# A change to a kernel

A Trainium2 kernel in raw Bass. Each change is traced through the code before it is run; then its result is given, and at the end why.

## The inputs

From the reference program:

~~~python
D_MODEL = 1024
BATCH = 1
SEQ = 512
DEPTH = 1
RWKV_HEADS = 8
RWKV_HEAD = 64
RWKV_W = RWKV_HEADS * RWKV_HEAD
DIFF_HEADS = 4
DIFF_QK = 64
DIFF_V = 2 * DIFF_QK
DIFF_W = DIFF_HEADS * DIFF_V
MIX_W = RWKV_W + DIFF_W
DECAY_LORA = 64
ICLR_LORA = 64
GATE_LORA = 160
RWKV_COLS = [RWKV_W, RWKV_W, RWKV_W, DECAY_LORA, ICLR_LORA, GATE_LORA]
SHIFT_COLS = sum(RWKV_COLS)
DIFF_COLS = [DIFF_HEADS * 2 * DIFF_QK, DIFF_HEADS * 2 * DIFF_QK, DIFF_W]
PROJ_W = SHIFT_COLS + sum(DIFF_COLS)
D_FF = 2816
FFN_RES = 0.5
Q_BLOCK = 128
NORM_EPS = 1e-6
GN_EPS = 64e-5
SUBLN_EPS = 1e-5
_first_inputs = first_inputs
_narrow_inputs = first_inputs
GRID_W = 64
CTX_LEN = 256
D_CONV = 1024
CONV_WIDTH = 31
N_HEADS = 8
QK_NOPE = 128
QK_ROPE = 64
V_DIM = 128
Q_LORA = 384
KV_LORA = 256
ROPE_THETA = 10000.0
ATTN_SCALE = (QK_NOPE + QK_ROPE) ** -0.5
D_FF_2 = ((8 * D_MODEL // 3 + 255) // 256) * 256
EPS = 1e-6
_OFF_Q = 2 * D_CONV
_OFF_KV = _OFF_Q + Q_LORA
_OFF_KR = _OFF_KV + KV_LORA
def setup_inputs(seed=0):
    out = dict(first_inputs(seed))
    for name, value in second_inputs(seed + 1).items():
        if name != "x":
            out[name + "_2"] = value
    for name, value in third_inputs(seed + 2).items():
        if name != "x":
            out[name + "_3"] = value
    return out
def setup_inputs(seed=0):
    import zlib
    import numpy as np
    out = dict(_drawn_inputs(seed))
    spreads = {}
    factors = {'g_q_2': 3.362,
     'g_kv_2': 3.874,
     'ln1_g_3': 2.697,
     'p_3': 5.81,
     'ln1_b_3': 6.504,
     'ple_gate_w_3': 8.0,
     'ple_proj_w_3': 5.798}
    for name, (base, spread) in spreads.items():
        noise = np.random.default_rng([zlib.crc32(name.encode()), seed]).standard_normal(out[name].shape)
        drawn = base * np.exp(spread * noise) if base else spread * noise
        out[name] = __import__('jax').numpy.asarray(drawn.astype(out[name].dtype))
    for name, factor in factors.items():
        out[name] = (out[name] * factor).astype(out[name].dtype)
    return out
~~~

## The kernel

This version passes the check below. Parts that the changes do not touch are left out, as marked.

~~~python
import itertools
from contextlib import ExitStack, contextmanager
import concourse.bass as bass
from concourse import mybir
F32 = mybir.dt.float32
F32R = mybir.dt.float32r
ALU = mybir.AluOpType
ACT = mybir.ActivationFunctionType
AX = mybir.AxisListType
P = 128
SEQ = 512
TT = SEQ // P
CTX = 256
KEYS = CTX + SEQ
D = 1024
DT = D // P
RAW = 3
SPLIT = 3
# ... lines 19 to 30 left out
POOLS = (2, 4, 8, 16)
# ... lines 32 to 40 left out
]
VEC = {}
NVEC = 0
for _name, _n in VEC_COLS:
# ... lines 45 to 51 stand in the diff
STACK = 16512
PERSISTENT = (STACK + 4 * (3 * RAW * CHUNK + NVEC + len(MATS) * P + 4 + 2 * DT + 48 + 16 + DT * SEQ) + 95) // 32 * 32
SEM_SETS = (200, 224)
MACRO_SETS = (104, 152)
# ... lines 56 to 58 left out
def stage(nc, *names):
    first = SEM_SETS[_uses[0] % 2]
    _uses[0] += 1
    with ExitStack() as ctx:
        sems = [ctx.enter_context(nc.semaphore(n, first + i)) for i, n in enumerate(names)]
        with nc.Block() as block:
            yield (block, *sems)
        nc.gpsimd.sem_clear(range(first, first + len(names)))
class Macro:
# ... lines 68 to 94 left out
def bcast_mid(ap, n):
    return ap.rearrange("p (a m) -> p a m", a=1).broadcast_to([ap.shape[0], n, ap.shape[1]])
# ... lines 97 to 120 left out
def linear(k, n, unroll, entries, evac_act, evac_dve, banks=4, sems=(), pool=None, credits=()):
    g0 = k.chunk
    k.chunk += n
    with stage(k.nc, "acc_free", *sems) as (block, acc_free, *more):
        S = Kit()
        S.acc_free = acc_free
        S.more = more
        @block.sync
        def _(sp):
            for c in range(g0, g0 + n):
                next_load(k, sp, c)
        @block.scalar
        def _(act):
            for i in range(n):
                next_hi(k, act, g0 + i)
                evac_act(act, i // unroll, i % unroll, S)
        @block.vector
        def _(dve):
            dve.sem_inc(acc_free, banks)
            for name, first in credits:
                dve.sem_inc(more[sems.index(name)], first)
            for i in range(n):
                next_lo(k, dve, g0 + i)
                evac_dve(dve, i // unroll, i % unroll, S)
        if pool is not None:
            @block.gpsimd
            def _(gp):
                pool(gp, S)
# ... lines 149 to 169 left out
def dense(k, n_out, kt, h, evac_act, evac_dve, sems=(), banks=4, pool=None, credits=()):
# ... lines 171 to 180 left out
        def at(eng, j, b, S):
            if b % per == per - 1:
                fl = b // per
                evac(eng, j * tiles + fl, j * (tiles // 2) + fl // 2, fl % banks, S)
        return at
    linear(k, n_out * per, unroll, entries, wrap(evac_act), wrap(evac_dve), banks, sems, pool,
# ... lines 187 to 189 left out
class Background:
    def __init__(self, k, ctx, n, h, banks, evac_act, evac_dve, first=104):
        self.k, self.n, self.h, self.banks = k, n, h, banks
        self.evac_act, self.evac_dve = evac_act, evac_dve
        self.g0, self.at = k.chunk, 0
        k.chunk += n
        self.left, self.passed = (ctx.enter_context(k.nc.semaphore(name, first + i))
                                  for i, name in enumerate(("background_left", "background_passed")))
    def gaps(self, *counts):
        out = []
        for c in counts:
            end = min(8 * self.n, self.at + c)
            out.append(range(self.at, end))
            self.at = end
        return out
# ... lines 205 to 208 left out
    def sp(self, sp, gaps):
        for gap in gaps:
            for i in self.ended(gap):
                next_load(self.k, sp, self.g0 + i)
    def pe(self, pe, gap):
        for s in gap:
            i, t = s // 8, s % 8
            if t == 0:
                pe.wait_ge(self.k.split_ready, self.g0 + i + 1)
                if i >= len(self.banks):
                    pe.wait_ge(self.left, i - len(self.banks) + 1)
# ... lines 220 to 223 left out
    def act(self, act, gap):
        for i in self.ended(gap):
            next_hi(self.k, act, self.g0 + i)
            self.evac_act(act, i, self)
    def dve(self, dve, gap):
        for i in self.ended(gap):
            next_lo(self.k, dve, self.g0 + i)
            self.evac_dve(dve, i, self)
class Idle:
    def gaps(self, *counts):
        return [range(0)] * len(counts)
    def sp(self, sp, gaps):
        pass
    def pe(self, pe, gap):
        pass
    def act(self, act, gap):
        pass
    def dve(self, dve, gap):
        pass
# ... lines 243 to 246 left out
def norm(k, src, nt, n, width, eps, gain, dst, shift=None, center=False, scale_x=None):
    split = isinstance(dst, tuple)
    names = ("sq_ready", "sq_used", "sum_ready", "log_ready", "rstd_ready", "mean_ready", "centred",
             "scaled", "shifted", "hi_ready", "lo_ready")
    with ExitStack() as ctx:
        sq = ctx.enter_context(k.nc.sbuf_tensor(k.name("sq"), [P, 2, n], F32))
        val = ctx.enter_context(k.nc.sbuf_tensor(k.name("val"), [P, 2, n], F32))
# ... lines 254 to 317 left out
def swiglu(k, h, mid):
    with ExitStack() as ctx:
        sg = ctx.enter_context(k.nc.sbuf_tensor(k.name("sg"), [P, 2, SEQ], F32))
# ... lines 321 to 342 left out
        def _(dve):
            dve.scalar_tensor_tensor(dst[:, :, :], y[:, :, :], half, dst[:, :, :],
                                     ALU.mult, ALU.add).then_inc(added, 1)
# ... lines 346 to 348 left out
        def _(act):
            for t in range(nt):
                act.activation(dst[0][:, t0 + t, :], src[:, t, :], ACT.Copy).then_inc(hi_ready, 1)
        @block.vector
        def _(dve):
            for t in range(nt):
                dve.wait_ge(hi_ready, t + 1)
                dve.tensor_tensor(dst[1][:, t0 + t, :], src[:, t, :], dst[0][:, t0 + t, :].bitcast(F32),
                                  ALU.subtract).then_inc(lo_ready, 1)
# ... lines 358 to 368 left out
class Feed:
    def __init__(self, k, m, x, gain, h, sq, tmp, rs, bank):
        self.k, self.x, self.gain, self.h, self.sq, self.tmp, self.rs = k, x, gain, h, sq, tmp, rs
        self.bank = bank
        self.hi, self.lo, self.sq_ready = m.sem("feed_hi"), m.sem("feed_lo"), m.sem("feed_sq_ready")
        self.sq_used, self.logged, self.rs_ready = m.sem("feed_sq_used"), m.sem("feed_log"), m.sem("feed_rs")
# ... lines 375 to 384 left out
        act.activation(self.rs, self.tmp, ACT.Exp, scale=-0.5).then_inc(self.rs_ready, 1)
# ... lines 386 to 406 left out
class Factor:
    def __init__(self, k, m, x, sq, tmp, rs, bank, eps=1e-6):
        self.k, self.x, self.sq, self.tmp, self.rs, self.bank, self.eps = k, x, sq, tmp, rs, bank, eps
        self.sq_ready, self.sq_used = m.sem("factor_sq_ready"), m.sem("factor_sq_used")
        self.logged, self.rs_ready = m.sem("factor_log"), m.sem("factor_rs")
# ... lines 412 to 420 left out
        act.activation(self.rs, self.tmp, ACT.Exp, scale=-0.5).then_inc(self.rs_ready, 1)
    pe_square = Feed.pe_square
class Copies:
    def __init__(self, k, m, tiles, h):
        self.k, self.tiles, self.h = k, tiles, h
        self.hi, self.lo = m.sem("copy_hi"), m.sem("copy_lo")
# ... lines 427 to 443 left out
    def __init__(self, k, m, feed, mid, sg, up):
        self.k, self.feed, self.mid, self.sg, self.up = k, feed, mid, sg, up
        self.g0 = k.chunk
        k.chunk += 2 * FFT
        self.gated, self.silu, self.upped = m.sem("gated"), m.sem("silu_ready"), m.sem("upped")
        self.prod, self.mid_hi, self.mid_lo = m.sem("prod_ready"), m.sem("mid_hi"), m.sem("mid_lo")
    def sp(self, sp):
        for i in range(2 * FFT):
            next_load(self.k, sp, self.g0 + i)
# ... lines 453 to 496 left out
    def __init__(self, k, m, tiles, rows, ring, free):
        self.k, self.tiles, self.rows, self.ring, self.free = k, tiles, rows, ring, free
        self.c_landed, self.c_ready, self.used = m.sem("c_landed"), m.sem("c_ready"), m.sem("mod_used")
        self.landed = [m.sem("mod_landed0"), m.sem("mod_landed1")]
# ... lines 501 to 507 left out
    def sp(self, sp, i):
        if i == 0:
            sp.wait_ge(self.k.chunk_done, self.free)
            sp.dma_start(self.rows, self.k.c_rows).then_inc(self.c_landed, 16)
            self.load(sp, 0)
            self.load(sp, 1)
        elif i >= 3:
            self.load(sp, i - 1)
    def act(self, act):
        act.wait_ge(self.c_landed, 16)
        act.activation(self.rows, self.rows, ACT.Silu).then_inc(self.c_ready, 1)
# ... lines 519 to 536 left out
    def __init__(self, k, m, kt, src, gain, x, y, sq, acc, tmp, a, bank, lead=None, src_ready=None,
                 free=(), mod=None):
        self.k, self.kt, self.src, self.gain, self.x, self.y = k, kt, src, gain, x, y
        self.sq, self.acc, self.tmp, self.a, self.bank = sq, acc, tmp, a, bank
# ... lines 541 to 547 left out
    def sp(self, sp):
        for i in range(DT * self.per):
            next_load(self.k, sp, self.g0 + i)
            if self.mod:
                self.mod.sp(sp, i)
# ... lines 553 to 581 left out
        last = DT * self.per - 1
# ... lines 583 to 604 left out
        act.activation(self.a, self.tmp, ACT.Exp, scale=-0.5).then_inc(self.a_ready, 1)
# ... lines 606 to 614 left out
    def dve(self, dve):
        for i in range(DT * self.per):
            next_lo(self.k, dve, self.g0 + i)
            if self.mod:
                self.mod.dve(dve, i)
            if i % self.per == 0 and i:
                self.dve_sum(dve, i // self.per - 1)
# ... lines 622 to 636 left out
    def __init__(self, k, m, feed, rw, pj, late, rest):
        self.k, self.feed, self.rw, self.pj, self.late, self.rest = k, feed, rw, pj, late, rest
        self.g0 = k.chunk
        k.chunk += SHIFTED
        self.left, self.late_ready, self.mixed = m.sem("left_bank"), m.sem("late_ready"), m.sem("mixed")
    def sp(self, sp):
        for i in range(SHIFTED):
            next_load(self.k, sp, self.g0 + i)
# ... lines 645 to 679 left out
def fold(k, l):
    return k.mats[:, MAT["fold0"] + l // 2, 64 * (l % 2):64 * (l % 2) + 64]
def invert(k, at, xt, tmp, bg=Idle(), slices=(0, 0), pairs=4):
    nc = k.nc
    with ExitStack() as ctx:
        block, m0_ready, masked, t_done, t_copied, x_done, x_added, xt_added, xt_begun = ctx.enter_context(stage(
            nc, "m0_ready", "masked", "t_done", "t_copied", "x_done", "x_added", "xt_added", "xt_begun"))
        width = 64 * pairs
        split = lambda ap: ap.rearrange("p (a n) -> p a n", a=pairs)
        x, t, m = ([tmp[:, 2 * i + g, 0:width] for g in range(2)] for i in range(3))
        eye = k.mats[:, MAT["eye"], 0:64]
        tx, out = [k.ps[:, g, 0:width] for g in range(2)], [k.ps[:, 2 + g, 0:width] for g in range(2)]
        blocks = [(slice(64 * b, 64 * b + 64), slice(64 * p, 64 * p + 64)) for p in range(pairs) for b in range(2)]
        levels = 6
        gaps = bg.gaps(*slices * (levels - 1))
        @block.sync
        def _(sp):
            bg.sp(sp, gaps)
# ... lines 698 to 766 left out
def transpose_tiles(k, pairs):
    with stage(k.nc, "turned", "copied") as (block, turned, copied):
        jobs = [(src, dst, T) for src, dst in pairs for T in range(TT)]
# ... lines 770 to 779 left out
        def _(act):
            for n, (src, dst, T) in enumerate(jobs):
                act.wait_ge(turned, n + 1)
                act.activation(dst[:, T, :], k.ps[:, n % 4, :], ACT.Copy).then_inc(copied, 1)
# ... lines 784 to 797 left out
        def _(pe):
            pe.wait_ge(prod, 2)
            pe.matmul(k.ps[:, 4, 0:2], mat(k, "ones"), lam[:, 0:2], start=True, stop=True).then_inc(summed, 1)
            for T in range(TT):
                for c in range(4):
                    mm = pe.transpose(k.ps[:, T, c * P:(c + 1) * P], v[:, c, T * P:(T + 1) * P], mat(k, "ident"))
                mm.then_inc(turned, 1)
        @block.scalar
        def _(act):
            act.wait_ge(summed, 1)
            act.activation(lam[:, 2:4], k.ps[:, 4, 0:2], ACT.Exp).then_inc(exped, 1)
            for T in range(TT):
                act.wait_ge(turned, T + 1)
                act.activation(vt[:, T, :], k.ps[:, T, :], ACT.Copy).then_inc(copied, 1)
class DiffAttention:
    JOBS = [(h, i) for h in range(4) for i in range(TT)]
    STEPS = 2 * len(JOBS) + 2
    def __init__(self, k, ctx, q, kk, vt, yd, s, pt, st, neg_lam):
        self.k, self.q, self.kk, self.vt, self.yd = k, q, kk, vt, yd
        self.s, self.pt, self.st, self.neg_lam = s, pt, st, neg_lam
        self.at = 0
# ... lines 819 to 823 left out
    def gaps(self, *counts):
        out = []
        for c in counts:
            end = min(self.STEPS, self.at + c)
            out.append(range(self.at, end))
            self.at = end
        return out
    def sp(self, sp, gaps):
        pass
    def pe(self, pe, gap):
        k, jobs = self.k, self.JOBS
        for step in gap:
            n = step // 2
            if step % 2 == 0:
# ... lines 838 to 846 left out
                if n < len(jobs):
                    h, i = jobs[n]
                    w = (i + 1) * P
                    if n:
                        pe.wait_ge(self.masked, 2 * n)
# ... lines 852 to 865 left out
    def dve(self, dve, gap):
        k, s, st = self.k, self.s, self.st
        for step in gap:
# ... lines 869 to 872 left out
            if step % 2 == 0:
# ... lines 874 to 876 left out
                for c in range(2):
# ... lines 878 to 880 left out
                    dve.tensor_tensor(s[:, e, w - P:w], k.ps[:, 4 + c, w - P:w], mat(k, "after"),
                                      ALU.add).then_inc(self.masked, 1)
                for c in range(2):
                    e = 2 * (n % 2) + c
                    dve.wait_ge(self.masked, 2 * n + c + 1)
# ... lines 886 to 905 left out
    def act(self, act, gap):
        k, jobs, s, st = self.k, self.JOBS, self.s, self.st
        for step in gap:
# ... lines 909 to 929 left out
def rwkv_prepare(k, rw, v_tok, sig, iclr, kk, sq, th, lora, pc, w65, i65, p65, q65, one65, lora_d, bg):
    wa, r, key, v = rw[:, 0, :], rw[:, 3:7, :], rw[:, 7:11, :], rw[:, 11:15, :]
    ch = lambda ap: ap.rearrange("p (a n) -> p a n", n=64)
    flat = lambda t: t[:, :, :].rearrange("p a n -> p (a n)")
    gaps = bg.gaps(12, 24, 24, 9, 9, 9, 9)
    names = ("loaded", "turned", "v_kept", "tanh_ready", "up_done", "sig_ready", "kk_ready", "sq_ready", "sum_ready",
             "clamped", "log_ready", "inv_ready", "kk_done", "init")
    more = ("w_ready", "iw_ready", "p_ready", "ip_ready", "t1", "key_ready", "rk_ready", "bonus", "b1", "done")
    with ExitStack() as ctx:
# ... lines 939 to 944 left out
        def _(sp):
            sp.dma_start(lora[:, :], lora_d).then_inc(loaded, 16)
            bg.sp(sp, gaps)
        @block.tensor
        def _(pe):
# ... lines 950 to 956 left out
            pe.wait_ge(v_kept, TT)
# ... lines 958 to 978 left out
        def _(act):
            act.activation(th[:, :], wa[0:64, :], ACT.Tanh).then_inc(tanh_ready, 1)
            for T in range(TT):
                act.wait_ge(turned, T + 1)
                act.activation(v_tok[:, T, :], k.ps[:, T, :], ACT.Copy).then_inc(v_kept, 1)
# ... lines 984 to 1009 left out
        def _(dve):
            for c in range(4):
                dve.tensor_scalar(kk[:, c, :], key[:, c, :], col(k, "k_k", c), None, ALU.mult).then_inc(kk_ready, 1)
# ... lines 1013 to 1028 left out
            for c in range(4):
# ... lines 1030 to 1033 left out
                dve.scalar_tensor_tensor(key[:, c, :], sq[:, c, :], 1.0, key[:, c, :], ALU.add,
# ... lines 1035 to 1037 left out
                dve.scalar_tensor_tensor(sq[:, c, :], r[:, c, :], col(k, "r_k", c), key[:, c, :],
# ... lines 1039 to 1052 left out
                dve.tensor_tensor(ch(r[:, c, :]), ch(r[:, c, :]), p65[:, :, 1:65], ALU.mult).then_inc(done, 1)
                dve.tensor_copy(pc[:, c, :], p65[:, :, 64:65].rearrange("p a n -> p (a n)")).then_inc(done, 1)
                dve.wait_ge(ip_ready, c + 1)
                dve.tensor_tensor(ch(iclr[:, c, :]), ch(iclr[:, c, :]), q65[:, :, 1:65], ALU.mult).then_inc(done, 1)
                dve.tensor_tensor(ch(key[:, c, :]), ch(key[:, c, :]), q65[:, :, 1:65], ALU.mult).then_inc(done, 1)
# ... lines 1058 to 1100 stand in the diff
                    dve.wait_ge(v_ready, n - 1)
# ... lines 1102 to 1123 stand in the diff
    r, gate, bonus, out = rw[:, 3:7, :], rw[:, 7:11, :], rw[:, 11:15, :], rw[:, 3:7, :]
    with macro(nc, first=104, counted=False) as m:
        (zeroed, as_ready, r0_ready, u_done, u_ready, s_done, sum_ready, s_ready, y_done, y_half, y_ready,
         loaded, sig_ready, squared, bank_full, bank_left, diff_log, diff_rs, biased,
# ... lines 1128 to 1132 left out
        block = m.block
        AS, U = (0, 5), (1, 6)
        def rows(j):
            return slice(64 * (j % 2), 64 * (j % 2) + 64)
        def cols(f):
            return slice(256 * f, 256 * f + 256)
        def head(h):
            return h // 2, slice(64 * (h % 2), 64 * (h % 2) + 64), slice(h * 64, h * 64 + 64)
        def beside(pe, j):
# ... lines 1142 to 1155 left out
        def _(sp):
            sp.dma_start(g_up[:, :, :], g_up_d.rearrange("p (a n) -> p a n", a=2)).then_inc(loaded, 16)
            sp.wait_ge(loaded, 16)
        @block.gpsimd
        def _(gp):
            for c in range(4):
                gp.tensor_tensor(sq_d[:, c, :], yd[:, c, :], yd[:, c, :], ALU.mult).then_inc(squared, 1)
        @block.tensor
        def _(pe):
            for j in range(8):
                tp, T, tk = rows(j), j // 2, slice(64 * j, 64 * j + 64)
                S = s2[:, j % 2, :, :]
# ... lines 1168 to 1184 left out
                if j < 7:
                    for h in range(8):
                        c, hp, hc = head(h)
                        pe.matmul(k.ps[hp, 2, c * 64:c * 64 + 64], k_tok[tp, T, hc], v_tok[tp, T, hc],
                                  start=h < 2, stop=False, skip_group_check=True)
                    for h in range(8):
                        c, hp, hc = head(h)
# ... lines 1192 to 1204 left out
                for h in range(8):
                    c, hp, hc = head(h)
# ... lines 1207 to 1219 left out
        def _(act):
# ... lines 1221 to 1227 left out
            for j in range(8):
# ... lines 1229 to 1234 left out
                if j == 0:
                    act.activation(rw[:, 1, :], rw[:, 1, :], ACT.Sigmoid).then_inc(sig_ready, 1)
                    act.activation(rw[0:32, 2, :], rw[0:32, 2, :], ACT.Sigmoid).then_inc(sig_ready, 1)
# ... lines 1238 to 1256 left out
        def _(dve):
# ... lines 1258 to 1276 left out
            for j in range(8):
# ... lines 1278 to 1290 left out
                for q in range(2):
                    hp, o = slice(64 * q, 64 * q + 64), slice(64 * q, 64 * q + 64)
                    if j:
                        dve.wait_ge(s_ready, 2 * j - 1 + q)
                    dve.tensor_tensor(tmp[hp, :, :], k.ps[hp, 2, 0:256].rearrange("p (a n) -> p a n", n=64),
                                      s2[hp, j % 2, :, o], ALU.add).then_inc(sum_ready, 1)
                for q in range(2):
                    hp, o = slice(64 * q, 64 * q + 64), slice(64 * q, 64 * q + 64)
# ... lines 1299 to 1326 left out
def mixer(k, rw, qkv, yd, bg, rs, lora_d, g_up_d):
    nc = k.nc
    q, kk_d, v_d = qkv[:, 0:4, :], qkv[:, 4:8, :], qkv[:, 8:12, :]
    four = lambda name, kb: at(k, name, kb, [P, 4, SEQ])
    v_tok, sig, b_t, a_t, sq = (four(n, kb) for n, kb in (
        ("v_tok", 30), ("sig", 94), ("b_t", 102), ("a_t", 110), ("sq", 118)))
    lora, th, pc = at(k, "lora", 130.5, [P, 512]), at(k, "th", 132.5, [64, SEQ]), at(k, "pc", 134.5, [P, 4, 8])
    w65, i65, p65, q65, one65 = (at(k, n, kb, [P, 8, 65]) for n, kb in (
        ("w65", 138), ("i65", 140.0625), ("p65", 142.125), ("q65", 126), ("one65", 128.0625)))
    rwkv_prepare(k, rw, v_tok, sig, b_t, a_t, sq, th, lora, pc, w65, i65, p65, q65, one65, lora_d, bg)
    assert bg.at == 8 * bg.n
# ... lines 1338 to 1351 stand in the diff
    g_up = at(k, "g_up", 138, [P, 2, 512])
    transpose_tiles(k, [(b_t, b_tok), (rw[:, 7:11, :], k_tok)])
    rwkv_scan_and_finish(k, rw, a_t, pc, v_tok, b_tok, k_tok, xt, arb, rv, y, yd, lam, g_up, g_up_d,
                         at(k, "state", 70, [P, 2, 4, P]), at(k, "r0", 74, [P, 512]), at(k, "u", 76, [P, 512]),
                         at(k, "sum", 78, [P, 4, 64]), four("sq_d", 102), four("lg_y", 54), four("sq_y", 62),
                         four("yg", 86))
def at(k, name, kb, shape, dtype=F32):
    return k.nc.alloc_sbuf_tensor_at(k.name(name), shape, dtype, offset=k.arena + int(kb * 1024))
def parts(k, name, kb, n):
    return at(k, name + "_hi", kb, [P, n, SEQ], F32R), at(k, name + "_lo", kb + 2 * n, [P, n, SEQ], F32R)
def block_rings(k):
    sg, up, sq = (at(k, n, kb, [P, 2, SEQ]) for n, kb in (("sg", 120), ("up", 124), ("sq", 128)))
    acc, a, rs = (at(k, n, kb, [P, SEQ]) for n, kb in (("acc", 132), ("a", 134), ("rs", 136)))
    return sg, up, sq, acc[:, :], a[:, :], rs[:, :]
def first_feed_forward(k, x, vecs, mats, x_t, rw, hm):
# ... lines 1367 to 1374 left out
    with macro(nc) as m:
# ... lines 1376 to 1386 left out
        def _(sp):
# ... lines 1388 to 1393 left out
            sp.dma_start(k.mats[:, 0:2, :], ms[:, 0:2, :]).then_inc(ones_in, 16)
# ... lines 1395 to 1397 left out
            sp.dma_start(k.mats[:, 2:, :], ms[:, 2:, :]).then_inc(mats_in, 16)
# ... lines 1399 to 1406 left out
        def _(gp):
            for i, e in enumerate((1e-6, 64e-5, 1e-5, 10.397207708399179)):
                gp.memset(k.epsb[:, i:i + 1], e).then_inc(eps_made, 1)
# ... lines 1410 to 1451 left out
        def _(pe):
            pe.wait_ge(ones_in, 16)
            glu.pe(pe)
            down.pe(pe)
            proj.pe(pe)
# ... lines 1457 to 1477 left out
        def _(sp):
            mixed.sp(sp)
            glu.sp(sp)
            down.sp(sp)
# ... lines 1482 to 1512 left out
        def _(pe):
            mixed.pe(pe)
            glu.pe(pe)
            down.pe(pe)
            for t in range(DT):
                factor.pe_square(pe, t)
    return rs
def first_block(k, x, vecs, mats, x_t, lora_d, g_up_d):
    nc = k.nc
    with nc.sbuf_tensor("arena_place", [P, 144 * 256], F32), ExitStack() as ctx:
        rw, qkv, hm = at(k, "rw", 0, [P, 15, SEQ]), at(k, "qkv", 38, [P, 12, SEQ]), parts(k, "hm", 62, DT)
        rs = first_feed_forward(k, x, vecs, mats, x_t, rw, hm)
        def dve_evac(dve, i, bg):
            dve.wait_ge(k.chunk_done, bg.g0 + i + 1)
            dve.tensor_tensor(qkv[:, i, :], bg.bank(i), rs, ALU.mult).then_inc(bg.left, 1)
        bg = Background(k, ctx, 12, hm, (6, 7), nothing, dve_evac, 196)
# ... lines 1529 to 1559 left out
class Shift:
    def __init__(self, k, m, x, gain, shift, rs, val, h):
        self.k, self.x, self.gain, self.shift, self.rs, self.val, self.h = k, x, gain, shift, rs, val, h
        self.val_ready, self.hi, self.lo = m.sem("shift_val"), m.sem("shift_hi"), m.sem("shift_lo")
# ... lines 1564 to 1590 left out
        def _(sp):
            sp.dma_start(cx[:, :, :], ctx_d.rearrange("p (t n) -> p t n", n=CTX)).then_inc(landed, 16)
            for i in range(32):
                next_load(k, sp, g0 + i)
                if i == 3:
                    sp.dma_start(x_saved, x[:, :, :]).then_inc(saved, 16)
            sp.wait_ge(saved, 16)
        @m.block.gpsimd
        def _(gp):
            gp.memset(u[:, :, 0:HALO], 0.0).then_inc(zeroed, 1)
            gp.memset(u[:, :, HALO + SEQ:], 0.0).then_inc(zeroed, 1)
# ... lines 1602 to 1694 left out
    bank = lambda o: k.ps[:, ring[o % 6], :]
# ... lines 1696 to 1722 left out
        def _(sp):
            sp.dma_start(table[:, :, :], rope_d.rearrange("p (a n) -> p a n", a=2)).then_inc(table_in, 16)
            for i in range(16):
                next_load(k, sp, g0 + i)
            sp.wait_ge(table_in, 16)
# ... lines 1728 to 1962 left out
        jobs = [(h, i) for h in range(8) for i in range(TT)]
# ... lines 1964 to 2044 left out
def scaled_by(k, other, dst, more=None):
# ... lines 2046 to 2063 left out
        hc = at(k, "hc_hi", 112, [P, DT, CTX], F32R), at(k, "hc_lo", 120, [P, DT, CTX], F32R)
# ... lines 2065 to 2090 left out
    sq, rs_c, tmp = at(k, "conv_sq", 22, [P, 4, SEQ]), at(k, "conv_factor", 30, [P, SEQ]), at(k, "conv_log", 32, [P, SEQ])
# ... lines 2092 to 2103 left out
        def _(sp):
            for i in range(24):
                next_load(k, sp, g0 + i)
                if i == 0:
                    sp.wait_ge(copies.lo, DT)
                    sp.dma_start(x[:, :, :], x_saved).then_inc(x_in, 16)
            sp.wait_ge(x_in, 16)
# ... lines 2111 to 2254 left out
    sg, up, sq, acc, a, _ = block_rings(k)
# ... lines 2256 to 2272 left out
        def _(sp):
            for c in range(g0, gp0 + 4):
                next_load(k, sp, c)
        @m.block.gpsimd
        def _(gp):
            gp.wait_ge(k.chunk_done, gp0)
            gp.memset(pool_in[:, :, 0:16], 0.0).then_inc(zeroed, 1)
# ... lines 2280 to 2419 left out
        block, sq_ready, sum_ready, log_ready, rs_ready, done = ctx.enter_context(
            stage(k.nc, "sq_ready", "sum_ready", "log_ready", "rs_ready", "done"))
        gaps = bg.gaps(*[slices] * (n_tiles // 4))
        @block.sync
        def _(sp):
            bg.sp(sp, gaps)
# ... lines 2426 to 2482 left out
    steps = list(itertools.accumulate(w.bit_length() - 1 for w in POOLS))
# ... lines 2484 to 2487 left out
        zeroed, step, diff, d_hi, d_lo, pool_done, pool_left = (
            m.sem(n) for n in ("zeroed", "step", "pool_diff", "d_hi", "d_lo", "pool_done", "pool_left"))
# ... lines 2490 to 2496 left out
        def _(sp):
            for c in range(b0, b0 + 34):
                next_load(k, sp, c)
            sp.wait_ge(mixed, DT)
            sp.dma_start(mix_d, mix[:, :, :]).then_inc(mix_saved, 16)
# ... lines 2502 to 2677 left out
                dve.tensor_tensor(d[:, i, 0:16], src[:, pad:pad + 16], k.mats[:, MAT["count"], 16 * i:16 * i + 16],
                                  ALU.mult).then_inc(plus, 1)
# ... lines 2680 to 2756 left out
        gaps = bg.gaps(*slices)
        @block.sync
        def _(sp):
            bg.sp(sp, gaps)
# ... lines 2761 to 2773 left out
                gp.tensor_tensor(four(di), four(dec), bcast_mid(mat(k, "incl"), 4), ALU.mult)\
                  .then_inc(incl_ready, 1)
                gp.wait_ge(incl_ready, n + 1)
                gp.tensor_tensor(four(dec), four(dec), bcast_mid(mat(k, "strict"), 4), ALU.mult)\
# ... lines 2778 to 2839 left out
    def __init__(self, k, m, x, sq, mean, rs, eps):
        self.k, self.x, self.sq, self.mean, self.rs, self.eps = k, x, sq, mean, rs, eps
        self.mean_done, self.mean_ready, self.centred = m.sem("mean_done"), m.sem("mean_ready"), m.sem("centred")
        self.sq_ready, self.sq_used = m.sem("ln_sq_ready"), m.sem("ln_sq_used")
        self.logged, self.rs_ready = m.sem("ln_log"), m.sem("ln_rs")
    def pe_mean(self, pe, t, bank):
        mm = pe.matmul(self.k.ps[:, bank, :], mat(self.k, "ones"), self.x[:, t, :], start=t == 0, stop=t == DT - 1)
# ... lines 2847 to 2869 left out
def delta_scan_and_close(k, q, key, k_tok, v_tok, xt, attn, beta, egc, egl, o, gate, h, mix_d, p_d, out, bg, slices):
# ... lines 2871 to 2877 left out
    half = FF3T // 2
# ... lines 2879 to 2884 left out
    both = lambda b, rows: k.ps[rows, b:b + 2, :].rearrange("p a (h n) -> p (a h) n", n=P)
# ... lines 2886 to 2889 left out
    gaps = bg.gaps(*slices * 8)
# ... lines 2891 to 2897 left out
    with macro(k.nc, 150) as m:
# ... lines 2899 to 3161 left out
        def _(dve):
# ... lines 3163 to 3190 left out
            dve.wait_ge(bg.left, bg.n)
# ... lines 3192 to 3278 left out
def deltanet(k, qkv, h, pool_in, gate, mix_d, p_d, out):
    nc = k.nc
    q, key, v = qkv[:, 0:8, :], qkv[:, 8:16, :], qkv[:, 16:24, :]
    with ExitStack() as ctx:
# ... lines 3283 to 3286 left out
        def act_evac(act, i, bg):
            if i == 0:
                act.wait_ge(mix_saved, 16)
            if i < 8:
                act.activation(gate[:, i, :], bg.bank(i), ACT.Silu).then_inc(bg.left, 1)
            else:
                act.activation(bg.bank(i), bg.bank(i), ACT.Sigmoid).then_inc(bg.passed, 1)
        def dve_evac(dve, i, bg):
            if i >= 8:
                dve.wait_ge(bg.passed, i - 7)
                dve.tensor_tensor(gate[:, i - 8, :], gate[:, i - 8, :], bg.bank(i), ALU.mult).then_inc(bg.left, 1)
        k_tok, v_tok = at(k, "k_tok", 80, [P, TT, D]), at(k, "v_tok", 96, [P, TT, D])
        branches_front(k, h, qkv, pool_in, gate, k_tok, v_tok, beta, nbeta, g, egc, ekg, egl, mix_d, mix_saved)
        bg = Background(k, ctx, 16, h, (6, 7), act_evac, dve_evac)
        attn, xt = at(k, "attn", 112, [P, 8, TT, 64]), at(k, "xt", 120, [P, 8, TT, 64])
        a_t = [v[:, n // 2, 256 * (n % 2):256 * (n % 2) + 256] for n in range(4)]
# ... lines 3303 to 3318 left out
def bass_three_blocks(nc, wstream, vecs, mats, x_t, lora, g_up, c_rows, wmod, ctx_t, rope_t, p_t, out):
# ... lines 3320 to 3327 left out
    with ExitStack() as ctx:
        sb = lambda n, s, d=F32: ctx.enter_context(nc.sbuf_tensor(n, s, d))
        k.ps = ctx.enter_context(nc.psum_tensor("ps", [P, 8, 512], F32))
# ... lines 3331 to 3334 left out
        k.chunk_done, k.hi_ready, k.split_ready = (
            ctx.enter_context(nc.semaphore(n, 252 + i)) for i, n in enumerate(("chunk_done", "w_hi_ready", "w_split")))
        k.vecs = sb("vecs", [P, NVEC])
        k.mats = sb("mats", [P, len(MATS), P])
# ... lines 3339 to 3341 left out
        k.half = sb("half_gains", [P, 2 * DT])
# ... lines 3343 to 3348 left out
        with stage(nc, "stream_end") as (block, _):
            @block.sync
            def _(sp):
                last = k.chunk + SPLIT + RAW
                for s in range(RAW):
                    sp.wait_ge(k.landed[s], 16 * len(range(s, last, RAW)))
# ... lines 3355 to 3385 left out
def _matrices():
# ... lines 3387 to 3389 left out
    m = {
        "ident": i == j, "ones": np.ones((P, P)), "ones64": same,
        "strict": same & (i < j), "incl": same & (i <= j), "strictT": same & (i > j),
        "after": np.where(j > i, NEG, 0.0),
        "swap": (i ^ 16) == j,
        "count": np.ones((P, 1)) * np.concatenate(
            [1.0 / np.minimum(np.arange(1, 17), w) for w in POOLS] + [np.zeros(64)])[None, :],
# ... lines 3397 to 3402 stand in the diff
    return np.stack([np.asarray(m[n], np.float32) for n in MATS], 1).reshape(P, -1)
def _rope_table():
    import numpy as np
    d, t = np.arange(P) % 64, np.arange(SEQ)
    inv = np.float32(10000.0) ** (-np.arange(0, 32, 2, dtype=np.float32) / np.float32(32))
    pos = np.where((d < 32)[:, None], t // 64, t % 64).astype(np.float32)
    ang = pos * inv[d % 16][:, None]
    sign = np.where(d & 16, 1.0, -1.0).astype(np.float32)[:, None]
    return np.concatenate([np.cos(ang), np.sin(ang) * sign], 1).astype(np.float32)
def _stream(i, stop):
# ... lines 3413 to 3415 left out
    if stop > 1:
        w = g("w_in")
        rw, df = w[:, :1824], w[:, 1824:]
        s += _dense(np.concatenate([rw[:, 1536:1664], rw[:, 1664:1824],
                                    np.zeros((D, 96), np.float32)], 1))
        s += _dense(rw[:, :1536]) + _dense(df) + _dense(g("w_o"))
# ... lines 3422 to 3503 left out
~~~

## The check

Each version is built for the chip and then run in the instruction-level simulator with its race detector on. The run must end, and the outputs must be finite and agree with the reference within bounds. A version can fail by a data race, a semaphore race, a deadlock, NaN or inf, wrong values, a read of memory that it has not written, or a refusal by the build. The simulator fills memory that was never written with NaN and refuses most reads of bytes that still belong to an earlier tile. The race detector takes semaphore waits and drains, with what follows from them, as order. Queue order serves between TensorE's matmuls and transposes, except in the row-tile case below; on another engine it does not order a compute instruction's write after an earlier compute instruction's read, whatever the distance. It also counts as data races, when nothing orders them, two engines on one PSUM bank and 32-partition quadrant, reads included; two matmuls from different row tiles of one tiling mode into one bank and quadrant; and two Pool instructions in which different Q7 cores both read or both write the same 16 partitions, the cores being counted from each operand's start partition. A wait on an engine's compute instruction covers its earlier compute instructions. Most reads of SBUF or PSUM bytes last written under another tensor's name are refused, padding included.

## Change 1, to the kernel above

~~~diff
--- before.py
+++ after.py
@@ -45,7 +45,7 @@
     VEC[_name] = NVEC
     NVEC += _n
 MATS = ["ident", "ones", "ones64", "strict", "incl", "strictT", "after",
-        "eye", "fold0", "fold1", "fold2", "swap", "count"]
+        "eye", "fold0", "fold1", "fold2", "swap", "count", "halves"]
 MAT = {n: i for i, n in enumerate(MATS)}
 class Kit:
     pass
@@ -1058,43 +1058,155 @@
                 dve.wait_ge(bonus, c + 1)
                 dve.tensor_tensor(v[:, c, :], v[:, c, :], k.ps[:, c, :], ALU.mult).then_inc(done, 1)
                 bg.dve(dve, gaps[3 + c])
-def rwkv_matrices(k, c, rw, a_t, b_t, v_tok, at, arb, rv, y, bg, slices):
+class Inverses:
+    PAIRS, LEVELS = 4, 6
+    STEPS = 2 * LEVELS - 1
+    BLOCKS = [(slice(64 * b, 64 * b + 64), slice(64 * p, 64 * p + 64)) for p in range(PAIRS) for b in range(2)]
+    def __init__(self, k, at, xt, tmp, at_ready, sems):
+        self.k, self.at, self.xt, self.at_ready = k, at, xt, at_ready
+        (self.masked, self.t_done, self.t_copied, self.x_done, self.x_added, self.xt_added, self.xt_begun) = sems
+        self.x, self.t, self.m = ([tmp[:, 2 * i + g, :] for g in range(2)] for i in range(3))
+        self.tx, self.out = ([k.ps[:, 2 + i, 256 * g:256 * g + 256] for g in range(2)] for i in range(2))
+    def twelve(self, c, l, g):
+        return 12 * c + 2 * l + g + 1
+    def ten(self, c, l, g):
+        return 10 * c + 2 * l + g - 1
+    def added(self, c, l, g):
+        return 10 * c + 2 * l + g + 1
+    def split(self, ap):
+        return ap.rearrange("p (a n) -> p a n", a=self.PAIRS)
+    def gp(self, gp, c):
+        k, split = self.k, self.split
+        eye = k.mats[:, MAT["eye"], 0:64]
+        for l in range(self.LEVELS):
+            for g in range(2):
+                if l == 0:
+                    gp.wait_ge(self.at_ready, 8 * c + 4 * g + 4)
+                    if c:
+                        gp.wait_ge(self.t_done, self.twelve(c - 1, self.LEVELS - 1, g))
+                else:
+                    gp.wait_ge(self.t_done, self.twelve(c, l - 1, g))
+                if l == 1:
+                    gp.wait_ge(self.xt_begun, 2 * c + g + 1)
+                gp.tensor_tensor(split(self.m[g]), split(self.at(c, g)), bcast_mid(fold(k, l), self.PAIRS), ALU.mult)\
+                  .then_inc(self.masked, 1)
+                if l == 0:
+                    gp.wait_ge(self.masked, self.twelve(c, 0, g))
+                    gp.tensor_tensor(split(self.xt(c, g)), split(self.m[g]), bcast_mid(eye, self.PAIRS), ALU.add)\
+                      .then_inc(self.xt_begun, 1)
+    def pe(self, pe, c, step):
+        k, l = self.k, (step + 1) // 2
+        for g in range(2):
+            m, x, t, tx, out, xt = self.m[g], self.x[g], self.t[g], self.tx[g], self.out[g], self.xt(c, g)
+            if step == 0:
+                pe.wait_ge(self.masked, self.twelve(c, 0, g))
+                for o, r in self.BLOCKS:
+                    mm = pe.matmul(tx[o, r], m[o, r], k.mats[o, MAT["ident"], o], start=True, stop=True)
+                mm.then_inc(self.t_done, 1)
+            elif step % 2:
+                pe.wait_ge(self.masked, self.twelve(c, l, g))
+                pe.wait_ge(self.x_added, self.added(c, l - 1, g))
+                for o, r in self.BLOCKS:
+                    mm = pe.matmul(tx[o, r], m[o, r], x[o, r], start=True, stop=True)
+                mm.then_inc(self.t_done, 1)
+            else:
+                pe.wait_ge(self.t_copied, self.ten(c, l, g))
+                if l == 1:
+                    pe.wait_ge(self.xt_begun, 2 * c + g + 1)
+                    if c:
+                        pe.wait_ge(self.xt_added, self.ten(c - 1, self.LEVELS - 1, g))
+                else:
+                    pe.wait_ge(self.xt_added, self.ten(c, l - 1, g))
+                for o, r in self.BLOCKS:
+                    if l < self.LEVELS - 1:
+                        pe.matmul(tx[o, r], xt[o, r], t[o, r], start=True, stop=True)
+                    mm = pe.matmul(out[o, r], t[o, r], xt[o, r], start=True, stop=True)
+                mm.then_inc(self.x_done, 1)
+    def act(self, act, c, step):
+        if step % 2 == 0:
+            return
+        l = (step + 1) // 2
+        for g in range(2):
+            act.wait_ge(self.t_done, self.twelve(c, l, g))
+            if l > 1:
+                act.wait_ge(self.x_done, self.ten(c, l - 1, g))
+            elif c:
+                act.wait_ge(self.x_done, self.ten(c - 1, self.LEVELS - 1, g))
+            act.activation(self.t[g], self.tx[g], ACT.Copy).then_inc(self.t_copied, 1)
+    def dve(self, dve, c, step):
+        if step % 2:
+            return
+        l, split = step // 2, self.split
+        for g in range(2):
+            x, xt = self.x[g], self.xt(c, g)
+            if l == 0:
+                dve.wait_ge(self.t_done, self.twelve(c, 0, g))
+                dve.tensor_tensor(split(x), split(self.tx[g]), bcast_mid(self.k.mats[:, MAT["eye"], 0:64], self.PAIRS),
+                                  ALU.add).then_inc(self.x_added, 1)
+                continue
+            dve.wait_ge(self.x_done, self.ten(c, l, g))
+            if l < self.LEVELS - 1:
+                dve.wait_ge(self.x_added, self.added(c, l - 1, g))
+                dve.tensor_tensor(x, x, self.tx[g], ALU.add).then_inc(self.x_added, 1)
+            if l > 1:
+                dve.wait_ge(self.xt_added, self.ten(c, l - 1, g))
+            dve.tensor_tensor(xt, xt, self.out[g], ALU.add).then_inc(self.xt_added, 1)
+def rwkv_matrices_and_inverses(k, rw, a_t, b_t, v_tok, tri, arb, rv, y, xt, tmp, diff):
     r, key = rw[:, 3:7, :], rw[:, 7:11, :]
     am = rw[:, 0, :].rearrange("p (a n) -> p a n", a=2)
-    jobs = [(q, T) for q in range(2) for T in range(TT)]
+    jobs = [(c, q, T) for c in range(4) for q in range(2) for T in range(TT)]
+    last = len(jobs)
+    halves = k.mats[:, MAT["halves"], :]
     names = ("mats_ready", "am_ready", "at_ready", "arb_ready", "v_ready", "kept")
-    with stage(k.nc, *names) as (block, mats_ready, am_ready, at_ready, arb_ready, v_ready, kept):
-        gaps = bg.gaps(*slices * 4)
+    more = ("masked", "t_done", "t_copied", "x_done", "x_added", "xt_added", "xt_begun")
+    with stage(k.nc, *names, *more) as (block, mats_ready, am_ready, at_ready, arb_ready, v_ready, kept, *sems):
+        inv = Inverses(k, lambda c, g: tri[c % 2][:, g, :],
+                       lambda c, g: xt[:, 2 * c + g, :, :].rearrange("p a n -> p (a n)"), tmp, at_ready, sems)
+        beside = ((0,), (1,), (), (2,), (3,), (), (4,), (5,), (), (6,), (7,), (), (8,), (9,), (10,), ())
+        begin, middle, end = (1, 1, 1, 2, 1, 1, 1, 2), (1, 0, 1, 0, 1, 1, 0, 1), (1, 1, 1, 1, 1, 0, 1, 1, 1, 0, 1)
+        gaps = diff.gaps(*begin, *middle * 3, *end)
+        def steps(n, half):
+            return [] if n < 8 else beside[2 * (n % 8) + half]
         def products(pe, n):
-            q, T = jobs[n]
+            c, q, T = jobs[n]
             ps, hp, tk = k.ps[:, n % 2, :], slice(64 * q, 64 * q + 64), slice(T * P, T * P + P)
             if n >= 2:
-                pe.wait_ge(arb_ready, 2 * (n - 1))
-            for m, (left, right) in enumerate(((key, a_t), (key, r), (b_t, a_t), (b_t, r))):
-                mm = pe.matmul(ps[:, m * P:m * P + P], left[hp, c, tk], right[hp, c, tk],
-                               start=True, stop=True)
+                pe.wait_ge(arb_ready, n - 1)
+                pe.wait_ge(kept, 2 * (n - 1))
+            for m, right in enumerate((a_t, r)):
+                pe.matmul(ps[:, m * P:m * P + P], key[hp, c, tk], right[hp, c, tk], start=True, stop=True)
+            for m, right in enumerate((a_t, r)):
+                for b in range(2):
+                    o, tb = slice(64 * b, 64 * b + 64), slice(T * P + 64 * b, T * P + 64 * b + 64)
+                    mm = pe.matmul(ps[o, 2 * P + 64 * m:2 * P + 64 * m + 64], b_t[hp, c, tb], right[hp, c, tb],
+                                   start=True, stop=True)
             mm.then_inc(mats_ready, 1)
-        @block.sync
-        def _(sp):
-            bg.sp(sp, gaps)
+        @block.gpsimd
+        def _(gp):
+            for c in range(4):
+                inv.gp(gp, c)
         @block.tensor
         def _(pe):
             products(pe, 0)
-            for n, (q, T) in enumerate(jobs):
-                if n + 1 < 8:
+            for n, (c, q, T) in enumerate(jobs):
+                if n + 1 < last:
                     products(pe, n + 1)
-                bg.pe(pe, gaps[n])
+                for step in steps(n, 0):
+                    inv.pe(pe, c - 1, step)
+                diff.pe(pe, gaps[n])
                 hp, hc = slice(64 * q, 64 * q + 64), slice(c * P + 64 * q, c * P + 64 * q + 64)
                 pe.wait_ge(am_ready, n + 1)
-                if n >= 2:
-                    pe.wait_ge(kept, 2 * (n - 1))
-                pe.matmul(k.ps[:, 2 + n % 2, 0:64], am[:, n % 2, 0:P], v_tok[:, T, hc],
-                          start=True, stop=True)
-                pe.matmul(k.ps[hp, 2 + n % 2, P:2 * P], v_tok[:, T, hc], am[:, n % 2, P:2 * P],
+                pe.matmul(k.ps[:, n % 2, 0:64], am[:, n % 2, 0:P], v_tok[:, T, hc], start=True, stop=True)
+                pe.matmul(k.ps[hp, n % 2, 64:64 + P], v_tok[:, T, hc], am[:, n % 2, P:2 * P],
                           start=True, stop=True).then_inc(v_ready, 1)
+                for step in steps(n, 1):
+                    inv.pe(pe, c - 1, step)
+            for step in range(inv.STEPS):
+                inv.pe(pe, 3, step)
+                diff.pe(pe, gaps[last + step])
         @block.vector
         def _(dve):
-            for n, (q, T) in enumerate(jobs):
+            for n, (c, q, T) in enumerate(jobs):
                 ps = k.ps[:, n % 2, :]
                 dve.wait_ge(mats_ready, n + 1)
                 if n >= 2:
@@ -1102,22 +1214,36 @@
                 dve.tensor_tensor(am[:, n % 2, :], ps[:, 0:2 * P],
                                   k.mats[:, MAT["strict"]:MAT["incl"] + 1, :].rearrange("p a n -> p (a n)"),
                                   ALU.mult).then_inc(am_ready, 1)
-                for b in range(2):
-                    o = slice(64 * b, 64 * b + 64)
-                    dve.tensor_tensor(at[o, q, 64 * T:64 * T + 64], ps[o, 2 * P + 64 * b:2 * P + 64 * b + 64],
-                                      k.mats[o, MAT["strict"], o], ALU.mult).then_inc(at_ready, 1)
-                    dve.tensor_tensor(arb[o, 2 * c + q, T, :], ps[o, 3 * P + 64 * b:3 * P + 64 * b + 64],
-                                      k.mats[o, MAT["incl"], o], ALU.mult).then_inc(arb_ready, 1)
-                bg.dve(dve, gaps[n])
+                if T == 0 and c > 1:
+                    dve.wait_ge(sems[0], inv.twelve(c - 2, inv.LEVELS - 1, q))
+                dve.tensor_tensor(tri[c % 2][:, q, 64 * T:64 * T + 64], ps[:, 2 * P:2 * P + 64], halves[:, 0:64],
+                                  ALU.mult).then_inc(at_ready, 1)
+                dve.tensor_tensor(arb[:, 2 * c + q, T, :], ps[:, 2 * P + 64:3 * P], halves[:, 64:P],
+                                  ALU.mult).then_inc(arb_ready, 1)
+                for step in steps(n, 0):
+                    inv.dve(dve, c - 1, step)
+                diff.dve(dve, gaps[n])
+                for step in steps(n, 1):
+                    inv.dve(dve, c - 1, step)
+            for step in range(inv.STEPS):
+                inv.dve(dve, 3, step)
+                diff.dve(dve, gaps[last + step])
         @block.scalar
         def _(act):
-            for n, (q, T) in enumerate(jobs):
+            for n, (c, q, T) in enumerate(jobs):
                 hp, hc = slice(64 * q, 64 * q + 64), slice(c * P + 64 * q, c * P + 64 * q + 64)
-                bg.act(act, gaps[n])
+                for step in steps(n, 0):
+                    inv.act(act, c - 1, step)
+                diff.act(act, gaps[n])
                 act.wait_ge(v_ready, n + 1)
-                act.activation(rv[:, T, hc], k.ps[:, 2 + n % 2, 0:64], ACT.Copy).then_inc(kept, 1)
-                act.activation(y[hp, c, T * P:(T + 1) * P], k.ps[hp, 2 + n % 2, P:2 * P], ACT.Copy)\
+                act.activation(rv[:, T, hc], k.ps[:, n % 2, 0:64], ACT.Copy).then_inc(kept, 1)
+                act.activation(y[hp, c, T * P:(T + 1) * P], k.ps[hp, n % 2, 64:64 + P], ACT.Copy)\
                    .then_inc(kept, 1)
+                for step in steps(n, 1):
+                    inv.act(act, c - 1, step)
+            for step in range(inv.STEPS):
+                inv.act(act, 3, step)
+                diff.act(act, gaps[last + step])
 def rwkv_scan_and_finish(k, rw, a_t, pc, v_tok, b_tok, k_tok, xt, arb, rv, y, yd, lam, g_up, g_up_d,
                          s2, r0, u, tmp, sq_d, lg, sq, yg):
     nc = k.nc
@@ -1338,14 +1464,11 @@
     vt, s, pt, rv, y, arb, xt = (four("vt", 62), four("scores", 70), four("probs_t", 78), four("rv", 86),
                                  four("y", 94), at(k, "arb", 118, [P, 8, TT, 64]), at(k, "xt", 126, [P, 8, TT, 64]))
     lam, st = at(k, "lam", 135, [P, 8]), at(k, "softmax_stats", 135.25, [P, 4, 8])
-    tri, tmp = at(k, "at", 54, [P, 2, 256]), at(k, "inverse_tmp", 56, [P, 6, 256])
+    tri, tmp = [at(k, "at", kb, [P, 2, 256]) for kb in (54, 138)], at(k, "inverse_tmp", 56, [P, 6, 256])
     attention_prepare(k, v_d, vt, lam)
     with ExitStack() as ctx:
         diff = DiffAttention(k, ctx, q, kk_d, vt, yd, s, pt, st, lam[:, 5:6])
-        for c in range(4):
-            rwkv_matrices(k, c, rw, a_t, b_t, v_tok, tri, arb, rv, y, diff, (1, 0))
-            invert(k, [tri[:, g, :] for g in range(2)],
-                   [xt[:, 2 * c + g, :, :].rearrange("p a n -> p (a n)") for g in range(2)], tmp, diff, (1, 0))
+        rwkv_matrices_and_inverses(k, rw, a_t, b_t, v_tok, tri, arb, rv, y, xt, tmp, diff)
         assert diff.at == diff.STEPS
         nc.gpsimd.sem_clear(range(112, 125))
     b_tok, k_tok = four("b_tok", 54), four("k_tok", 62)
@@ -3397,6 +3520,7 @@
     }
     a, b = np.arange(P)[:, None] % 64, np.arange(64)[None, :]
     m["eye"] = np.concatenate([a == b, np.zeros((P, 64), bool)], 1)
+    m["halves"] = np.concatenate([a < b, a <= b], 1)
     part = lambda s: (a // (2 * s) == b // (2 * s)) & (a // s % 2 == 0) & (b // s % 2 == 1)
     for l in range(3):
         m[f"fold{l}"] = np.concatenate([part(1 << 2 * l), part(2 << 2 * l)], 1)
~~~

### Trace

1. Hunks in order.
- Hunk 1: `MATS` gains "halves"; `k.mats` and `PERSISTENT` grow by 512 B per partition.
- Hunk 2: class `Inverses` (banks 2 and 3, halves of 256 columns per g, `tmp`, seven semaphores); one stage of 13 semaphores replaces `rwkv_matrices` and `invert`; products and v matmuls both use banks 0/1.
- Hunk 3: DVE writes `tri[c % 2]` and `arb` with `halves`; DVE and ACT interleave inverse steps.
- Hunk 4: `tri` becomes two tensors, at kb 54 and kb 138.
- Hunk 5: host matrix "halves" = [a < b | a <= b].

2. Space and semaphores. `SEM_SETS = (200, 224)` leaves 24 per set; 13 fit. The second `tri` covers kb 138 to 140, inside the 144 KiB arena, over the earlier `w65`; DVE writes it under its own name before gp reads it. The SBUF total cannot be formed, since `CHUNK` and `NVEC` are left out. The number of `stage` calls drops from 8 to 1; each stage still takes the set opposite its predecessor.

3. Gap counts. `begin` sums to 10, `middle` to 5, three times 15, `end` to 9: 34 = `STEPS` = 2·16+2. Lengths 8+24+11 = 43 = `last` + 11. The assert holds.

4. Step schedule. `beside[2*(n%8)+half]` gives, for n%8 = 0..7, (half 0, half 1): (0,1), (–,2), (3,–), (4,5), (–,6), (7,–), (8,9), (10,–). Jobs n = 8..15 run all eleven steps for c−1 = 0.

5. Counts. `masked` and `t_done` rise 12 per c (l = 0..5, two g): `twelve`. `t_copied`, `x_done`, `xt_added` rise for l = 1..5: `ten(0,1,0)` = 1, `ten(0,5,1)` = 10. `x_added` rises for l = 0..4: `added(0,0,0)` = 1. `at_ready` rises once per job, so `8c+4g+4` is the last T of q = g. All consistent.

6. Banks 0/1 in job n. Products n wait `arb_ready >= n-1` (DVE finished job n−2) and `kept >= 2(n-1)` (ACT finished job n−2). Those waits are sound. The v matmuls of job n now write bank n%2, columns 0:64 and 64:192, after `pe.wait_ge(am_ready, n + 1)`. DVE, in job n, issues three reads of the same bank: `ps[:, 0:2 * P]` (incrementing `am_ready`), then `ps[:, 2 * P:2 * P + 64]` (`at_ready`), then `ps[:, 2 * P + 64:3 * P]` (`arb_ready`). Does anything hold the v matmul until the second and third reads finish?

7. Job n = 0 on PE: products 0, products 1 (no waits, n < 2), `steps` empty, `diff.pe(pe, gaps[0])`, then `am_ready >= 1`, then the matmul into `k.ps[:, 0, 0:64]`, all 128 partitions of bank 0. The wait on `am_ready` covers DVE's first instruction and earlier ones, not the two later reads of bank 0. `gaps[0]` is diff step 0, n = 0; its printed wait `if n: pe.wait_ge(self.masked, 2 * n)` is skipped, and DVE's diff step 0 depends on PE's, not the reverse. The remaining diff lines are left out, but at step 0 PE cannot wait on a DVE diff instruction that needs its own scores. So PE's write to bank 0 is unordered against DVE's reads of bank 0, columns 256:384, same quadrants. In the old code the v matmuls went to `2 + n % 2`, away from the bank DVE read. The Trainium skill, page "PSUM — Partial Sum Buffer", states that two engines on one bank and quadrant collide even at disjoint columns, and the check counts it as a race. This occurs at n = 0.

8. Job n = 1: products 2 waits `arb_ready >= 1`, which covers job 0's DVE reads only. The v matmul into bank 1 waits `am_ready >= 2`; DVE's `tri` and `arb` reads of bank 1 for job 1 are again uncovered, unless a diff wait covers them: `gaps[1]` is step 1, whose PE lines are left out. In this job ACT's copies of bank 1 wait only `v_ready`, so they share the gap with DVE's reads too.

9. Inverse banks. `tx[0]` and `tx[1]` are columns 0:256 and 256:512 of bank 2; the old `invert` used banks g and 2+g separately. Step 0: PE writes `tx[0]`, raises `t_done` to 1, then writes `tx[1]` after `masked >= 2`. DVE reads `tx[0]` after `t_done >= 1`. PE's writes of `tx[1]` and DVE's read of `tx[0]` touch bank 2 on all quadrants with no wait between them: a second bank race, first reachable at n = 8. Step 1 repeats it with ACT's copy of `tx[0]`; bank 3 repeats it for `out`.

10. Row tiles. In products, the `b_t` matmuls take operands from partitions `hp` (one row tile) and write column tiles `o`; one bank per job, one q per job, and bank reuse waits on `arb_ready` and `kept`. The v matmuls use 128 rows, another tiling mode. `BLOCKS` write output partitions `o` equal to their row tile, so different row tiles land in different quadrants. No finding.

11. Operand legality. `ps[:, 256:320] * halves[:, 0:64]` has one PSUM input. gp reads only SBUF: `tri`, `m`, `mats`. The `halves` load falls in `k.mats[:, 2:, :]`. On rows p, `a = p % 64` reproduces the diagonal blocks of "strict" and "incl".

12. `tri` reuse. DVE at T == 0, c > 1 waits `masked >= twelve(c-2, 5, q)`, the last gp read of that slot's g = q part. For c = 2, n = 16: value 11; gp reaches it after `t_done >= twelve(0,4,0)` = 9, raised by PE step 7 at n = 13. No cycle.

13. Deadlock test at n = 8. PE step 0 waits `masked >= 1`, needing `at_ready >= 4`; g = 1 needs `at_ready >= 8` (job 7) and, on gp, only its own `masked`. Step 1 waits `x_added` from DVE step 0 in the same job, which follows `mats_ready >= 9`, already raised. DVE step 2 at n = 9 follows PE step 2, which waits `t_copied` from ACT step 1 at n = 8, after `v_ready >= 9`. Every wait is met by earlier-placed work.

14. Weighing. The first fault is step 7: at job 0 the v matmul writes bank 0 while DVE's `tri` and `arb` reads of bank 0 are covered by no wait, a missing order present on every schedule. Step 9 adds the shared-bank conflict on banks 2 and 3 from n = 8. No build refusal or deadlock was found. The forecast is a data race on a PSUM bank.

Verdict before the run: it fails with a data race (chance of passing: 4 in 100).

### Result

The version failed with a data race.

~~~text
PsumBankConflict: PSUM bank conflict (core 0): PE WRITE(ps) and the earlier DVE READ(ps) both use PSUM bank 0, partitions 0-31, and nothing orders them: the earlier instruction is DVE instruction #379 and engine PE is only synchronized with DVE instructions through #377.
Prior Instruction I-6041 : DVE TensorTensor out=[dt.float32@arb_40_4218_set:[[2048, 128], [1, 64]]] in=[dt.float32@ps_set+320:[[4096, 128], [1, 64]], dt.float32@mats_set+1728:[[1792, 128], [1, 64]]] op=AluOpType.mult  update:S[arb_ready]++1
Current Instruction I-4428 :  PE Matmult wait:S[am_ready]>=1 out=[dt.float32@ps_set:[[4096, 128], [1, 64]]] in=[dt.float32@v_tok_22_3522_set:[[2048, 128], [1, 64]], dt.float32@rw_1_49_set:[[7680, 128], [1, 128]]] start_tensor_calc=True stop_tensor_calc=True tile_size=(128, 128) tile_position=(0, 0) 
~~~

## Trying a fix

Steps 6 and 7 found it: DVE #379 is job 0's `arb` read of bank 0, while `am_ready>=1` reaches only #377. The v matmul needs `arb_ready`. Step 9's sharing of banks 2 and 3 needs one bank per g, with waits on `xt_added`.

~~~diff
--- before.py
+++ after.py
@@ -1067,5 +1067,5 @@
         (self.masked, self.t_done, self.t_copied, self.x_done, self.x_added, self.xt_added, self.xt_begun) = sems
         self.x, self.t, self.m = ([tmp[:, 2 * i + g, :] for g in range(2)] for i in range(3))
-        self.tx, self.out = ([k.ps[:, 2 + i, 256 * g:256 * g + 256] for g in range(2)] for i in range(2))
+        self.tx, self.out = ([k.ps[:, 2 + g, 256 * i:256 * i + 256] for g in range(2)] for i in range(2))
     def twelve(self, c, l, g):
         return 12 * c + 2 * l + g + 1
@@ -1101,4 +1101,6 @@
             if step == 0:
                 pe.wait_ge(self.masked, self.twelve(c, 0, g))
+                if c:
+                    pe.wait_ge(self.xt_added, self.ten(c - 1, self.LEVELS - 1, g))
                 for o, r in self.BLOCKS:
                     mm = pe.matmul(tx[o, r], m[o, r], k.mats[o, MAT["ident"], o], start=True, stop=True)
@@ -1107,4 +1109,6 @@
                 pe.wait_ge(self.masked, self.twelve(c, l, g))
                 pe.wait_ge(self.x_added, self.added(c, l - 1, g))
+                if l > 1:
+                    pe.wait_ge(self.xt_added, self.ten(c, l - 1, g))
                 for o, r in self.BLOCKS:
                     mm = pe.matmul(tx[o, r], m[o, r], x[o, r], start=True, stop=True)
@@ -1197,4 +1201,5 @@
                 hp, hc = slice(64 * q, 64 * q + 64), slice(c * P + 64 * q, c * P + 64 * q + 64)
                 pe.wait_ge(am_ready, n + 1)
+                pe.wait_ge(arb_ready, n + 1)
                 pe.matmul(k.ps[:, n % 2, 0:64], am[:, n % 2, 0:P], v_tok[:, T, hc], start=True, stop=True)
                 pe.matmul(k.ps[hp, n % 2, 64:64 + P], v_tok[:, T, hc], am[:, n % 2, P:2 * P],
~~~

`arb_ready >= n + 1` follows all three DVE reads of job n. With `tx[g]` and `out[g]` in bank 2+g, the added `xt_added` waits put every DVE read of `out` before the next write of `tx`, and ACT's copy follows through `t_done`. The DVE adds waited for stand in earlier steps, so no cycle appears. The risk left is a left-out diff line that meets the new schedule badly. Chance of passing: 83 in 100.

The patched version passed the check.

The run confirms that the patched version passes the check; it was not run on a chip. The patch cures the fault. It gives up the overlap of the v matmuls with the `tri` and `arb` reads, and that of a g's next `tx` matmuls with DVE's add from `out`. The kept `am_ready` wait is now redundant. No run tested the bank layout and `xt_added` waits alone, so their need is not proven.

## Why change 1 failed

The rule comes from the check and from the Trainium skill, page "PSUM — Partial Sum Buffer": two engines may not use one bank and quadrant at once, even on disjoint columns. By that page an overlap on trn2 raises `PSUM_COLLISION` and mostly gives the reader wrong data (not run). Before the change the `am_ready` wait was enough against DVE, because the v matmuls wrote bank `2 + n % 2`, which DVE did not read in that stage; the `kept` wait covered ACT's copies.

The trace in hindsight. Step 7 decided it and holds, with the job, bank and pair that the message names. It rested partly on left-out `DiffAttention` lines ("DVE's diff step 0 depends on PE's"); the message settles that doubt for job 0. Step 8's doubt about diff waits at job 1 stays open, because the failing run stopped at job 0. The bank 2 and 3 conflict of step 9 was not reached there, and the patched version changes that layout. The result shows that the build accepted the kernel, which settles the space sum left unformed in step 2.

To carry over. When a change moves a matmul's output into a PSUM bank that another engine reads with several instructions, check that the matmul is ordered after the last of those reads in its quadrants, by a wait on that read or on something that follows it. Disjoint columns in the same bank and quadrant give no protection.
